# A change to a kernel

A Trainium2 kernel in raw Bass. Each change is traced through the code before it is run; then its result is given, and at the end why.

## The inputs

From the reference program:

~~~python
D_MODEL = 2048
BATCH = 1
SEQ = 256
DEPTH = 2
HEAD_DIM = 128
GRID_W = 64
BLOCK = 128
EPS = 1e-6
A_HEADS = 8
NA_ROWS = 8
NA_COLS = 16
B_Q_HEADS = 8
B_KV_HEADS = 2
AXIAL_THETA = 10000.0
C_Q_HEADS = 12
C_KV_HEADS = 4
C_WINDOW = 128
C_SIDE_BLOCKS = -(-C_WINDOW // BLOCK)
D_DILATIONS = ((128, 1), (512, 4), (2048, 16))
D_GROUPS = len(D_DILATIONS)
D_SLOTS = 4
D_Q_HEADS = D_GROUPS * D_SLOTS
ROPE_THETA = 500000.0
ROPE_DIMS = HEAD_DIM // 4
FFN_HIDDEN = ((-(-8 * D_MODEL // 3)) + 255) // 256 * 256
N_EVEN = (DEPTH + 1) // 2
N_ODD = DEPTH // 2
AB_IN = (3 * A_HEADS + B_Q_HEADS + 2 * B_KV_HEADS) * HEAD_DIM
AB_OUT = (A_HEADS + B_Q_HEADS) * HEAD_DIM
CD_IN = (C_Q_HEADS + 2 * C_KV_HEADS + D_Q_HEADS + 2 * D_SLOTS) * HEAD_DIM
CD_OUT = (C_Q_HEADS + D_SLOTS) * HEAD_DIM
kernel_name = "hybrid_natten_axial_window_dilated_encoder"
_drawn_inputs = setup_inputs
def setup_inputs(seed: int = 0) -> dict:
    key = jax.random.key(seed)
    ks = jax.random.split(key, 20)
    nrm = lambda k, shape, sc: jax.random.normal(k, shape, jnp.float32) * sc
    gain = lambda k, shape: 1.0 + 0.05 * jax.random.normal(k, shape, jnp.float32)
    return {
        "x": nrm(ks[0], (BATCH, SEQ, D_MODEL), 1.0),
        "attn_norm": gain(ks[1], (DEPTH, D_MODEL)),
        "ffn_norm": gain(ks[2], (DEPTH, D_MODEL)),
        "ab_w_in": nrm(ks[3], (N_EVEN, D_MODEL, AB_IN), D_MODEL ** -0.5),
        "ab_w_out": nrm(ks[4], (N_EVEN, AB_OUT, D_MODEL), AB_OUT ** -0.5),
        "a_q_norm": gain(ks[5], (N_EVEN, HEAD_DIM)),
        "a_k_norm": gain(ks[6], (N_EVEN, HEAD_DIM)),
        "a_rpb": nrm(ks[7], (N_EVEN, A_HEADS, 2 * NA_ROWS - 1, 2 * NA_COLS - 1), 0.5),
        "b_q_norm": gain(ks[8], (N_EVEN, HEAD_DIM)),
        "b_k_norm": gain(ks[9], (N_EVEN, HEAD_DIM)),
        "cd_w_in": nrm(ks[10], (N_ODD, D_MODEL, CD_IN), D_MODEL ** -0.5),
        "cd_w_out": nrm(ks[11], (N_ODD, CD_OUT, D_MODEL), CD_OUT ** -0.5),
        "c_q_norm": gain(ks[12], (N_ODD, HEAD_DIM)),
        "c_k_norm": gain(ks[13], (N_ODD, HEAD_DIM)),
        "c_sink": nrm(ks[14], (N_ODD, C_Q_HEADS), 0.5),
        "d_q_norm": gain(ks[15], (N_ODD, HEAD_DIM)),
        "d_k_norm": gain(ks[16], (N_ODD, HEAD_DIM)),
        "w_gate": nrm(ks[17], (DEPTH, D_MODEL, FFN_HIDDEN), D_MODEL ** -0.5),
        "w_up": nrm(ks[18], (DEPTH, D_MODEL, FFN_HIDDEN), D_MODEL ** -0.5),
        "w_down": nrm(ks[19], (DEPTH, FFN_HIDDEN, D_MODEL), FFN_HIDDEN ** -0.5),
    }
def setup_inputs(seed=0):
    import zlib
    import numpy as np
    out = dict(_drawn_inputs(seed))
    spreads = {}
    factors = {'attn_norm': 2.739,
     'a_q_norm': 5.45,
     'a_k_norm': 6.192,
     'b_q_norm': 8.0,
     'b_k_norm': 8.0,
     'c_q_norm': 8.0,
     'c_k_norm': 8.0,
     'c_sink': 8.0,
     'd_q_norm': 8.0,
     'd_k_norm': 8.0}
    for name, (base, spread) in spreads.items():
        noise = np.random.default_rng([zlib.crc32(name.encode()), seed]).standard_normal(out[name].shape)
        drawn = base * np.exp(spread * noise) if base else spread * noise
        out[name] = __import__('jax').numpy.asarray(drawn.astype(out[name].dtype))
    for name, factor in factors.items():
        out[name] = (out[name] * factor).astype(out[name].dtype)
    return out
~~~

## The kernel

This version passes the check below. Parts that the changes do not touch are left out, as marked.

~~~python
from contextlib import ExitStack
import concourse.bass as bass
from concourse import mybir
F32 = mybir.dt.float32
F32R = mybir.dt.float32r
BF16 = mybir.dt.bfloat16
ALU = mybir.AluOpType
ACT = mybir.ActivationFunctionType
AX = mybir.AxisListType
P = 128
SEQ = 256
TOK = SEQ // P
D_MODEL = 2048
FFN = 5632
DH = 128
N = 512
KC = D_MODEL // P
HC = FFN // P
XT = D_MODEL // N
HT = FFN // N
# ... lines 21 to 23 left out
RING = 4
LEAD = RING - 1
UC = 2
KU = KC // UC
assert KU % RING == 0
PAIRS = HC // 2
SEVEN = (((6, 9, 12, 15, 18), (5, 8, 11, 14)), ((6, 9, 12, 15, 18), (3, 6, 9, 12, 15, 18)))
SEVENS = [[(d, p) for d in range(2) for p in SEVEN[layer][d]] for layer in range(2)]
# ... lines 32 to 36 left out
TU = 2 * PAIRS
TWIN_END = [[[max(i for i, (tile, _) in enumerate(units) if tile == j) for j in range(2)] for units in twins]
            for twins in TWIN_UNITS]
SEVEN_END = [[2 * sevens[-1] + 1 for sevens in twins] for twins in SEVEN]
# ... lines 41 to 59 stand in the diff
COMBINE_AT = 2 * UP_SEVEN[-1] + 1 + RING
assert UP_TILES % 2 == 0
AB_TILES = [(8, "kv_b", 0), (6, "q_b", 0), (7, "q_b", 4), (0, "q_a", 0), (2, "k_a", 0), (4, "v_a", 0),
# ... lines 63 to 76 left out
OUT_UNITS = [(n, k) for half in range(2) for n in range(2) for k in range(4 * half, 4 * half + 4)]
# ... lines 78 to 143 left out
    for layer, (tiles, items, chunks) in enumerate(((AB_TILES, AB_ITEMS, AB_CHUNKS), (CD_TILES, CD_ITEMS, CD_CHUNKS))):
# ... lines 145 to 161 left out
        self.eng, self.sem, self.n = eng, sem, 0
# ... lines 163 to 166 left out
def encoder(nc, x, attn_gain, ffn_gain, ab_w_in, ab_w_out, a_gain, a_bias, b_gain, cd_w_in, cd_w_out,
            cd_gain, cd_gain_rot, sink, w_gate, w_up, w_down, ident, ident16, masks, axial, partial, out):
    ph, mixers, n_units = plan()
    with ExitStack() as ctx:
        def sb(name, shape, dt=F32, c=ctx):
            return c.enter_context(nc.sbuf_tensor(name, shape, dt))
        def sem(name):
            return ctx.enter_context(nc.semaphore(name))
# ... lines 175 to 202 left out
        with ExitStack() as norm:
            xt_hi = sb("xt_hi", [P, KC, SEQ], F32R, c=norm)
            xt_lo = sb("xt_lo", [P, KC, SEQ], F32R, c=norm)
# ... lines 206 to 209 left out
        a_raw = sb("a_raw", [P, UC, SEQ])
        s_hi = sb("s_hi", [P, 4, P], F32R)
        s_lo = sb("s_lo", [P, 4, P], F32R)
        w_raw = sb("w_raw", [P, RING, UC, N])
        w_hi = sb("w_hi", [P, RING, UC, N], F32R)
        w_lo = sb("w_lo", [P, RING, UC, N], F32R)
        stages = sb("stages", [P, 4, TOK, N])
        stage = [stages[:, k] for k in range(4)]
        with ExitStack() as down:
            rows_hi_sb = sb("rows_hi_sb", [P, 4, P], F32R, c=down)
            rows_lo_sb = sb("rows_lo_sb", [P, 4, P], F32R, c=down)
        probs = sb("probs", [P, 3, TOK, SEQ])
        turn_sb = sb("turn_sb", [P, 4, SEQ])
        with ExitStack() as mix:
# ... lines 224 to 226 left out
            with ExitStack() as cd:
                mask_c = sb("mask_c", [P, TOK, SEQ], BF16, c=cd)
# ... lines 229 to 236 stand in the diff
            kt_b = sb("kt_b", [P, 1, 4, TOK, 2, 32], c=ab)
            v_b = sb("v_b", [P, TOK, 2 * DH], c=ab)
# ... lines 239 to 260 left out
        ht_hi = sb("ht_hi", [P, HC, SEQ], F32R)
        ht_lo = sb("ht_lo", [P, HC, SEQ], F32R)
# ... lines 263 to 277 left out
        hi_ready = sem("hi_ready")
        lo_ready = sem("lo_ready")
# ... lines 280 to 316 left out
        stored = sem("stored")
        s_summed = sem("s_summed")
        s_hi_ready = sem("s_hi_ready")
        s_ready = sem("s_ready")
        t13_summed = sem("t13_summed")
        t24_summed = sem("t24_summed")
        th_ready = sem("th_ready")
        tl_ready = sem("tl_ready")
        seven_used = sem("seven_used")
        p1_copied = sem("p1_copied")
        combined = sem("combined")
# ... lines 328 to 332 left out
        extra_ready = sem("extra_ready")
        t2_summed = sem("t2_summed")
# ... lines 335 to 348 stand in the diff
        def only_bank(odd, which):
            return psum[:, (4 if odd else 0) + which, :]
        def plain_bank(d, j, tok):
            return bank_of(d == 0, j, tok)
# ... lines 353 to 365 stand in the diff
            return i + (layer * (UP_TILES + XT // 2) - UP_FIRST)
        def down_combination(layer, d):
            return (layer + 1) * UP_TILES + layer * XT // 2 + d
        def down_move(n):
            return mixers[0].move0 + len(mixers[0].qk_tiles) + 2 + HT + n
        def up_move(layer, i):
            return i + (mixers[layer].move0 + len(mixers[layer].qk_tiles) + 2)
        def up_unit(layer, i, idx):
            return i * UPU + (ph["up", layer]["u"] + idx)
        def turned_chunk(c):
            return turn_sb[:].rearrange("p a (t c i) -> p t a c i", t=TOK, c=4)[:, :, :, c, :]
        def twin_unit(layer, d, i):
            return ph["down", layer]["u"] + TU * d + i
# ... lines 379 to 455 left out
        def _(sp):
            def load(u, slot, src, c0, n, cols, first=False):
                if not first:
                    sp.wait_ge(lo_ready, u - RING + 1)
                rows = src[c0 * P:(c0 + n) * P, cols].rearrange("(c p) n -> p c n", p=P)
                sp.dma_start(w_raw[:, slot, 0:n, :], rows).then_inc(w_loaded[slot], 16)
            def load_first(cols):
                for c, loaded in enumerate((half_loaded, w_loaded[0])):
                    sp.dma_start(w_raw[:, 0, c, :], ab_w_in[c * P:c * P + P, cols]).then_inc(loaded, 16)
# ... lines 465 to 520 left out
            def move_probs(v):
                m = mixers[0]
                for n in range(AB_MOVED):
                    slot, use = n % 2, n // 2
                    if v == m.write_tick(n):
                        sp.wait_ge(probs_turned, n + 1)
                        if use:
                            sp.wait_ge(probs_landed[slot], 64 * use)
                        sp.dma_start(probs_dram[slot].rearrange("p b x -> p (b x)"),
                                     turned_probs(slot)).then_inc(probs_out[slot], 16)
                    if v == m.write_tick(n) + 2:
                        sp.wait_ge(probs_out[slot], 16 * (use + 1))
# ... lines 533 to 535 left out
                        for b in range(4):
                            rows = probs_dram[slot, :, b].rearrange("(a j) x -> j a x", a=4)
                            sp.dma_start(dst[32 * b:32 * b + 32], rows).then_inc(probs_landed[slot], 16)
# ... lines 539 to 618 left out
        def _(pe):
            def unit(u, slot, hi, lo, chunks, pair, use, first, last, other_banks=False):
                if isinstance(u, int) and u == 0:
                    for c, chunk in enumerate(chunks):
                        pe.wait_ge(*((half_lo, 1) if c == 0 else (lo_ready, 1)))
# ... lines 624 to 631 left out
                pe.wait_ge(lo_ready, u + 1)
# ... lines 633 to 655 left out
            def attention(layer, t):
                m = mixers[layer]
                for n, (kind, h, _, at, _) in enumerate(m.items):
                    if t == at:
# ... lines 660 to 662 left out
                        slot = 0 if kind == "d" else n % 3
# ... lines 664 to 721 left out
            for layer in range(2):
# ... lines 723 to 754 left out
                def seven_products(odd, u, slot, rows, p, sums, lows, s, rows_done, first, last):
                    a, b = slot, (slot + 1) % RING
                    t_hi_of, t_lo_of = sums[1], sums[2]
                    s_hi_of, s_lo_of = lows
                    pe.wait_ge(lo_ready, u + 1)
                    own(only_bank(odd, 0), rows, p, 0, 0, w_hi[:, a, 0, :], w_lo[:, a, 0, :], first, last)
                    mm = own(bank_of(odd, 0, 0), rows, p, 1, 0, w_hi[:, a, 1, :], w_lo[:, a, 1, :], False)
                    mm.then_inc(unit_used, 1)
                    pe.wait_ge(lo_ready, u + 2)
                    pe.wait_ge(s_ready, rows_done)
                    mm = three(bank_of(odd, 1, 0), s_hi_of[:, 3, :], s_lo_of[:, 3, :], w_hi[:, b, 1, :], w_lo[:, b, 1, :],
                               False)
                    mm.then_inc(unit_used, 1)
                    pe.wait_ge(tl_ready, s * 2 + 4)
                    for k, t, which in ((0, 0, 1), (2, 1, 3), (1, 2, 2)):
                        three(only_bank(odd, which), s_hi_of[:, k, :], s_lo_of[:, k, :], t_hi_of[:, t, :], t_lo_of[:, t, :],
                              first, last)
                    own(bank_of(odd, 0, 1), rows, p, 1, 1, t_hi_of[:, 3, :], t_lo_of[:, 3, :],
                        False).then_inc(seven_used, 1)
                def up_tile(i, odd, twin, first=False):
                    for idx, (j, p) in enumerate(UP_UNITS):
# ... lines 776 to 778 left out
                        elif idx == 0:
                            pe.wait_ge(acc_free[0], i * TOK + TOK * (pu["a"] - 1))
                            pe.wait_ge(acc_free[1], i * TOK + TOK * (pu["b"] - 1))
# ... lines 782 to 795 stand in the diff
                            for c in range(UC):
                                mm = own(bank_of(odd, j, tok), (xt_hi, xt_lo), p, c, tok, w_hi[:, idx % RING, c, :],
                                         w_lo[:, idx % RING, c, :], p == 0 and c == 0, idx == UP_END[j] and c == UC - 1)
# ... lines 799 to 808 left out
                def plain_unit(d, i, j, p):
                    if p == 0 and j == 0 and d:
                        pe.wait_ge(combined, down_combination(layer, d) + 1)
                    pe.wait_ge(lo_ready, twin_unit(layer, d, i) + 1)
                    for tok in range(TOK):
                        for c in range(UC):
                            mm = own(plain_bank(d, j, tok), (ht_hi, ht_lo), p, c, tok, w_hi[:, i % RING, c, :], w_lo[:, i % RING, c, :],
# ... lines 816 to 838 left out
        def _(act):
            def split(u, slot, n=UC, ring_full=True):
                act.wait_ge(w_loaded[slot], loads(u, slot))
                if ring_full:
                    act.wait_ge(unit_used, u - RING + 1)
                nc.scalar.activation(w_hi[:, slot, 0:n, :], w_raw[:, slot, 0:n, :], ACT.Copy).then_inc(hi_ready, 1)
# ... lines 845 to 870 left out
            def residual_hi(layer, name, n):
# ... lines 872 to 876 left out
                for half in range(2):
                    for c in range(2 * half, 2 * half + 2):
                        if moved(name, n):
                            dst = xt_hi[:, n * 4 + c, :].rearrange("p (t a i) -> p t a i", t=TOK, a=4)
                            src = residual_chunk(name, c)
                        else:
                            dst, src = chunk_of(xt_hi, n * 4, c), turn_sb[:, c, :]
                        ins = nc.scalar.activation(dst, src, ACT.Copy, scale=gain_of(gain, n * 4, c))
                    ins.then_inc(t_hi, 1)
            def store(n):
                dst = out.rearrange("(t p) n -> p t n", p=P)
                for tok in range(TOK):
                    act.wait_ge(added, TOK * n + tok + 1)
                    act.dma_start(dst[:, tok, n * N:n * N + N], stage[n % 2][:, tok, :]).then_inc(stored, 16)
            def split_lower(u, slot):
                act.wait_ge(w_loaded[slot], loads(u, slot))
                act.wait_ge(unit_used, u - RING + 1)
                nc.scalar.activation(w_hi[:, slot, 1, :], w_raw[:, slot, 1, :], ACT.Copy).then_inc(hi_ready, 1)
            def sums_hi(s, half, sums):
                raw, high, _ = sums
                act.wait_ge(seven_used, s + 1)
                act.wait_ge(t13_summed if half == 0 else t24_summed, s + 1)
                two = slice(2 * half, 2 * half + 2)
                nc.scalar.activation(high[:, two, :], raw[:, two, :], ACT.Copy).then_inc(th_ready, 1)
            def rows_hi(r, high, raw, s):
                if s is not None:
                    act.wait_ge(seven_used, s + 1)
                act.wait_ge(s_summed, r + 1)
                nc.scalar.activation(high, raw, ACT.Copy).then_inc(s_hi_ready, 1)
            def twin_tiles(layer):
                for d in range(XT // 2):
                    for i, (j, p) in enumerate(TWIN_UNITS[layer][d]):
                        u = twin_unit(layer, d, i)
                        seven = p in SEVEN[layer][d]
                        if seven and j == 1:
                            split_lower(u, i % RING)
                        else:
                            split(u, i % RING)
                        if d == 0:
                            finish_last(layer, i)
                        if layer == 0:
                            if TU * d + i in SSQ_AT:
                                residual_ssq(0, "down", SSQ_AT.index(TU * d + i))
                            if TU * d + i + 1 in PARTS_AT[:2]:
                                residual_hi(0, "down", PARTS_AT.index(TU * d + i + 1))
                        if seven and j == 0:
                            rows_hi(down_rows(layer, d, p), DOWN_S[layer][0][:], DOWN_S_RAW[layer], down_sum(layer, d, p))
                            for half in range(2):
                                sums_hi(down_sum(layer, d, p), half, DOWN_T[layer])
                        if i == SEVEN_END[layer][d] + LEAD:
                            act.wait_ge(seven_used, down_sum(layer, d, SEVEN[layer][d][-1]) + 2)
                            if d:
                                act.wait_ge(x_combined, 2 * layer + d)
                            nc.scalar.activation(stage[2][:, 0, :], seven_bank(d, 0), ACT.Copy).then_inc(p1_copied, 1)
# ... lines 931 to 937 left out
            def silu(layer, i, odd, twin):
                pu = ph["up", layer]
                if twin:
                    act.wait_ge(acc_free[0], i * 2 + (2 * pu["a"] + 2))
                elif i:
                    act.wait_ge(blocks_ready, up_move(layer, i - 1) + 1)
                for tok in range(TOK):
                    if not twin:
                        tok_done(0, tok, i + (pu["a"] + 1), up_unit(layer, i, UP_END[0] + 1))
                    src = stage[2][:, tok, :] if twin else bank_of(odd, 0, tok)
# ... lines 948 to 952 left out
            def hidden_hi(layer, i):
                act.wait_ge(landed, up_move(layer, i) * 64 + 64)
                for c in range(4):
                    dst = ht_hi[:, bass.ds(i * 4 + c, 1), :].rearrange("p c t -> p (c t)")
# ... lines 957 to 959 left out
            def finish_up(layer, i, odd, twin, idx, kind):
                if idx == (SILU_AT if twin else 1):
                    if isinstance(i, int) and i == 0:
                        act.wait_ge(rstd_ready, 2 * layer + 2)
                        act.wait_ge(x_stored, RES["down", layer] + 1)
                    silu(layer, i, odd, twin)
                if idx == kind[3] - 1:
                    hidden_hi(layer, i)
            def finish_last(layer, idx):
                finish_up(layer, HT - 1, False, True, idx, TENTH)
                if UPU + idx == NINTH[3] - 1:
                    hidden_hi(layer, HT - 2)
# ... lines 972 to 978 stand in the diff
                    if before is None:
                        if idx == LEAD + 2:
# ... lines 981 to 993 stand in the diff
                        act.wait_ge(seven_used, up_sum(layer, i, UP_QUADS - 1) + 2)
                        act.wait_ge(blocks_ready, up_move(layer, i - 1) + 1)
                        nc.scalar.activation(stage[2][:, 0, :], only_bank(odd, 0), ACT.Copy).then_inc(p1_copied, 1)
            def evacuate(layer, p):
# ... lines 998 to 1002 left out
                raw = stage[m.raw_stage(p)] if kind[0] in "qk" else None
                if kind[0] in "qk" and m.qk_rank[p] > 1:
                    act.wait_ge(blocks_ready, m.move0 + m.qk_rank[p] - 1)
                for tok in range(TOK):
# ... lines 1007 to 1009 left out
                    if kind == "kv_b":
                        nc.scalar.activation(v_b[:, tok, :], acc[:, 2 * DH:], ACT.Copy)
                        nc.scalar.activation(raw[:, tok, 0:2 * DH], acc[:, 0:2 * DH], ACT.Copy).then_inc(acc_free[0], 1)
                    elif kind[0] == "v":
                        dst = {"v_a": v_a, "v_c": v_c, "v_d": v_d}[kind][:, tok, h0 * DH:h0 * DH + N]
                        nc.scalar.activation(dst, acc, ACT.Copy, scale=scale).then_inc(acc_free[0], 1)
                    else:
                        nc.scalar.activation(raw[:, tok, :], acc, ACT.Copy, scale=scale).then_inc(acc_free[0], 1)
            def scale_first():
# ... lines 1019 to 1021 left out
                raw = stage[mixers[0].raw_stage(0)]
# ... lines 1023 to 1118 left out
            for layer in range(2):
                m, pi, po, pu, pd = mixers[layer], *(ph[s, layer] for s in ("in", "out", "up", "down"))
                for p in range(len(m.tiles)):
                    for k in range(KU):
# ... lines 1123 to 1127 left out
                        if u == 0:
                            act.wait_ge(half_loaded, 16)
                            nc.scalar.activation(w_hi[:, 0, 0, :], w_raw[:, 0, 0, :], ACT.Copy).then_inc(half_hi, 1)
                            input_hi(1)
                            act.wait_ge(w_loaded[0], 16)
                            nc.scalar.activation(w_hi[:, 0, 1, :], w_raw[:, 0, 1, :], ACT.Copy).then_inc(hi_ready, 1)
# ... lines 1134 to 1157 left out
                for i in range(len(OUT_UNITS)):
                    if i == LEAD:
                        evacuate(layer, len(m.tiles) - 1)
                    split(po["u"] + i, i % RING)
# ... lines 1162 to 1169 left out
                up_tile(layer, 1, True, True, FIRST)
                up_tile(layer, 2, False, True, TWIN)
                with act.Fori(0, (UP_LAST - 4) // 2) as j:
                    up_tile(layer, j * 2 + 3, True, True, TWIN, TWIN)
                    up_tile(layer, j * 2 + 4, False, True, TWIN, TWIN)
                up_tile(layer, UP_LAST - 1, True, True, TWIN, TWIN)
                up_tile(layer, UP_LAST, False, True, NINTH, TWIN)
                twin_tiles(layer)
            act.wait_ge(stored, 16 * TOK * (XT + 1))
        @block.vector
        def _(dve):
            step = Steps(dve, dve_step)
            nc.vector.memset(stage[3][:, 0, :], 0.0).then_inc(warm_ready, 1)
            def split(u, slot, n=UC):
                dve.wait_ge(hi_ready, u + 1)
                nc.vector.tensor_tensor(w_lo[:, slot, 0:n, :], w_raw[:, slot, 0:n, :],
                                        w_hi[:, slot, 0:n, :].bitcast(F32), ALU.subtract).then_inc(lo_ready, 1)
            def tok_done(pair, tok, uses, units):
                if tok == 0:
                    dve.wait_ge(acc_done[pair], uses)
                else:
                    dve.wait_ge(unit_used, units)
            def fill_to_xt(hi_count, bank, chunk, gain, gain_col):
                dve.wait_ge(t_hi, hi_count)
                for c in range(2):
                    hi = xt_hi[:, bass.ds(chunk + c, 1), :].rearrange("p c t -> p (c t)")
                    lo = xt_lo[:, bass.ds(chunk + c, 1), :].rearrange("p c t -> p (c t)")
                    ins = nc.vector.scalar_tensor_tensor(out=lo, in0=t_bank(bank)[:, c, :],
                                                         scalar=gain_x[:, gain, bass.ds(gain_col + c, 1)],
                                                         in1=hi.bitcast(F32), op0=ALU.mult, op1=ALU.subtract)
# ... lines 1200 to 1229 left out
            def residual_lo(layer, name, n):
# ... lines 1231 to 1235 left out
                for half in range(2):
                    dve.wait_ge(t_hi, n * 2 + (ph[name, layer]["th"] + half + 1))
# ... lines 1238 to 1312 left out
            def up_combine(layer, i, odd):
                c = up_combination(layer, i)
                dve.wait_ge(seven_used, up_sum(layer, i, UP_QUADS - 1) + 2)
                dve.wait_ge(blocks_ready, up_move(layer, i - 1) + 1)
                dve.wait_ge(p1_copied, c + 1)
                nc.vector.tensor_tensor(up_total, only_bank(odd, 2), stage[2][:, 0, :], ALU.add).then_inc(total_ready, 1)
                dve.wait_ge(total_ready, up_rank(layer, i) + 1)
                nc.vector.tensor_tensor(stage[3][:, 0, :], only_bank(odd, 1), up_total, ALU.add)
                nc.vector.tensor_tensor(stage[2][:, 1, :], only_bank(odd, 3), up_total, ALU.add).then_inc(extra_ready, 1)
# ... lines 1322 to 1376 left out
            def query_tile_work(layer, q, p, after):
                m = mixers[layer]
                kind = m.tiles[p][1]
                raw, spare = stage[m.raw_stage(p)], stage[2]
# ... lines 1381 to 1402 left out
            def key_tile_work(layer, q, p, after):
# ... lines 1404 to 1406 left out
                raw, spare = stage[m.raw_stage(p)], stage[2]
# ... lines 1408 to 1428 left out
            def attention(layer, t):
                m = mixers[layer]
                for n in m.pv:
                    kind, h, _, _, at = m.items[n]
                    if t == at + 1:
# ... lines 1434 to 1436 left out
                        nc.vector.tensor_tensor(by_parity(ht_lo[:, c, :], kind), o_view(kind),
                                                by_parity(ht_hi[:, c, :].bitcast(F32), kind),
                                                ALU.subtract).then_inc(ot_ready, 1)
# ... lines 1440 to 1444 left out
                for n, (kind, h, at, *_) in enumerate(m.items):
# ... lines 1446 to 1496 left out
                    if t == m.exp_tick(n) + 1:
# ... lines 1498 to 1508 left out
                        slot = 0 if kind == "d" else n % 3
# ... lines 1510 to 1527 left out
            def row_sums(r, p, rows, a_of, s_of):
                pair = slice(UC * p, UC * p + UC)
                if r:
                    dve.wait_ge(s_ready, r)
                step.then(nc.vector.tensor_tensor(a_of, rows[0][:, pair, :].bitcast(F32), rows[1][:, pair, :].bitcast(F32),
                                                  ALU.add))
                a11, a12, a21, a22 = (a_of[:, c, tok * P:tok * P + P] for tok in range(TOK) for c in range(UC))
                nc.vector.tensor_tensor(s_of[:, 2, :], a21, a11, ALU.subtract)
                step.then(nc.vector.tensor_tensor(s_of[:, 0, :], a21, a22, ALU.add))
                step.then(nc.vector.tensor_tensor(s_of[:, 1, :], s_of[:, 0, :], a11, ALU.subtract))
                nc.vector.tensor_tensor(s_of[:, 3, :], a12, s_of[:, 1, :], ALU.subtract).then_inc(s_summed, 1)
            def row_lows(r, raw, high, low):
                dve.wait_ge(s_hi_ready, r + 1)
                nc.vector.tensor_tensor(low, raw, high.bitcast(F32), ALU.subtract).then_inc(s_ready, 1)
            def loads(u, slot):
                if isinstance(u, int):
# ... lines 1544 to 1557 stand in the diff
                nc.vector.tensor_tensor(raw[:, 3, :], w_raw[:, a, 1, :], raw[:, 2, :], ALU.subtract).then_inc(t24_summed, 1)
                dve.wait_ge(t24_summed, s + 1)
            def sum_lows(s, sums):
                raw, high, low = sums
                for half in range(2):
                    dve.wait_ge(th_ready, s * 2 + (half + 1))
                    two = slice(2 * half, 2 * half + 2)
                    nc.vector.tensor_tensor(low[:, two, :], raw[:, two, :], high[:, two, :].bitcast(F32),
                                            ALU.subtract).then_inc(tl_ready, 1)
            def split_lower(u, b):
                dve.wait_ge(hi_ready, u + 1)
                nc.vector.tensor_tensor(w_lo[:, b, 1, :], w_raw[:, b, 1, :], w_hi[:, b, 1, :].bitcast(F32),
                                        ALU.subtract).then_inc(lo_ready, 1)
            def up_tile(layer, i, odd, twin, before, earlier=None):
                for idx, (j, p) in enumerate(UP_UNITS):
                    u = up_unit(layer, i, idx)
                    if before is None and idx == LEAD - 1:
                        residual_add(layer, "out", XT - 1)
                    if before:
# ... lines 1577 to 1583 stand in the diff
                        split(u, idx % RING)
                    if before is None:
                        if LEAD - 1 <= idx < LEAD + 3:
                            turn(layer, "out", XT - 1, idx - LEAD + 1)
# ... lines 1588 to 1603 stand in the diff
                def cols(j):
                    return slice((2 * d + j) * N, (2 * d + j) * N + N)
                dve.wait_ge(seven_used, down_sum(layer, d, SEVEN[layer][d][-1]) + 2)
# ... lines 1607 to 1619 left out
            def output_add(n):
# ... lines 1621 to 1624 left out
                for tok in range(TOK):
                    tok_done(0, tok, ph["down", 1]["a"] + n + 1, twin_unit(1, d, TWIN_END[1][d][j]) + 1)
                    nc.vector.tensor_tensor(stage[j][:, tok, :], plain_bank(d, j, tok), x_res[:, tok, n * N:n * N + N],
                                            ALU.add).then_inc(added, 1)
            def twin_tiles(layer):
                sums, rows_raw, rows_of = DOWN_T[layer], DOWN_S_RAW[layer], DOWN_S[layer]
                for d in range(XT // 2):
                    for i, (j, p) in enumerate(TWIN_UNITS[layer][d]):
                        at = TU * d + i
                        if d == 0:
                            finish_last(layer, i)
                        if layer == 1 and d == 1 and i == LEAD - 1:
                            output_add(1)
# ... lines 1638 to 1644 stand in the diff
                            if at in BLOCKS_AT:
                                residual_blocks(0, "down", BLOCKS_AT.index(at))
                            if 0 <= at - ADD_AT[2] < 4:
                                turn(0, "down", 2, at - ADD_AT[2])
# ... lines 1649 to 1663 stand in the diff
                        output_add(2 * d)
                if layer == 1:
                    output_add(XT - 1)
            for layer in range(2):
                m, pi, po, pu, pd = mixers[layer], *(ph[s, layer] for s in ("in", "out", "up", "down"))
                for p in range(len(m.tiles)):
                    for k in range(KU):
# ... lines 1671 to 1674 left out
                        if layer == 0 and p == 0 and k == 0:
                            dve.wait_ge(half_hi, 1)
                            nc.vector.tensor_tensor(w_lo[:, 0, 0, :], w_raw[:, 0, 0, :], w_hi[:, 0, 0, :].bitcast(F32),
                                                    ALU.subtract).then_inc(half_lo, 1)
                            input_lo(1)
                            dve.wait_ge(hi_ready, 1)
                            nc.vector.tensor_tensor(w_lo[:, 0, 1, :], w_raw[:, 0, 1, :], w_hi[:, 0, 1, :].bitcast(F32),
                                                    ALU.subtract).then_inc(lo_ready, 1)
# ... lines 1683 to 1732 left out
        def _(pool):
# ... lines 1734 to 1757 left out
            def keep_residual(layer, name):
                if name == "out":
                    for n in range(XT):
                        wait_residual(pool, layer, name, n)
                        nc.gpsimd.tensor_copy(x_res[:, :, n * N:n * N + N], stage[0][:]).then_inc(x_stored, 1)
                    return
                with pool.Fori(0, XT) as n:
                    wait_residual(pool, layer, name, n)
                    nc.gpsimd.tensor_copy(x_res[:, :, bass.ds(n * N, N)], stage[0][:]).then_inc(x_stored, 1)
# ... lines 1767 to 1775 left out
def rope_tables(pos, dims, theta):
    import numpy as np
    half = dims // 2
# ... lines 1779 to 1843 left out
~~~

## The check

Each version is built for the chip and then run in the instruction-level simulator with its race detector on. The run must end, and the outputs must be finite and agree with the reference within bounds. A version can fail by a data race, a semaphore race, a deadlock, NaN or inf, wrong values, a read of memory that it has not written, or a refusal by the build. The simulator fills memory that was never written with NaN and refuses most reads of bytes that still belong to an earlier tile.

## Change 1, to the kernel above

~~~diff
--- before.py
+++ after.py
@@ -41,19 +41,22 @@
 assert TU % RING == 0 and all(SEVEN_END[layer][d] < TWIN_END[layer][d][0] for layer in range(2) for d in range(2))
 ADD_AT = (TU - 1, TU + LEAD - 1, TU + TWIN_END[0][1][0] + LEAD)
 SSQ_AT = tuple(at + 3 for at in ADD_AT)
-BLOCKS_AT, OUT_AT, BACK_AT, PARTS_AT = (TU - 1, TU + 13), (TU + 5, TU + 18), (TU + 10, TU + 23), (TU + 12, TU + 26, 2 * TU - 1)
+BLOCKS_AT, OUT_AT, BACK_AT, PARTS_AT = (TU - 1, TU + 16), (TU + 6, TU + 24), (TU + 12, TU + 30), (TU + 15, TU + 33, 2 * TU - 1)
 UP_PAIRS = KU
 UP_PLAIN_END = 6
 UP_UNITS = [(j, p) for p in range(UP_PLAIN_END) for j in range(2)]
 UP_UNITS += [(j, p) for j in range(2) for p in range(UP_PLAIN_END, UP_PAIRS)]
 UPU = len(UP_UNITS)
 UP_END = [max(i for i, (tile, _) in enumerate(UP_UNITS) if tile == j) for j in range(2)]
-UP_SEVEN = (2, 5)
+UP_SEVEN = (1, 3, 5)
+UP_FIRST_SEVEN = UP_SEVEN[1:]
+UP_ROWS = UP_FIRST_SEVEN + UP_SEVEN[:1]
 UP_QUADS = len(UP_SEVEN)
 UP_FIRST, UP_LAST = 1, HT - 1
 UP_TILES = UP_LAST - UP_FIRST + 1
+UP_SUMS = UP_TILES * UP_QUADS + len(UP_FIRST_SEVEN) - UP_QUADS
 GATE_AT, SILU_AT, UP_AT = 1, 3, 4
-FIRST, TWIN = (3, 11, 14, 15), (12, UPU + 1, UPU + 6, UPU + 9)
+FIRST, TWIN = (3, 11, 14, 15), (12, UPU + 1, UPU + 4, UPU + 8)
 NINTH, TENTH = (12, UPU + 1, UPU + 4, UPU + 6), (8, 14, 20, 22)
 UP_KINDS = [FIRST] + [TWIN] * (UP_TILES - 2) + [NINTH, TENTH]
 assert len(UP_KINDS) == HT
@@ -229,8 +232,8 @@
                 mask_d = sb("mask_d", [P, TOK, 2, SEQ], BF16, c=cd)
         with ExitStack() as down:
             sums_raw = sb("sums_raw", [P, 4, N], c=down)
-        up_s_hi = sb("up_s_hi", [P, UP_QUADS, 4, P], F32R)
-        up_s_lo = sb("up_s_lo", [P, UP_QUADS, 4, P], F32R)
+        up_s_hi = sb("up_s_hi", [P, 2, 4, P], F32R)
+        up_s_lo = sb("up_s_lo", [P, 2, 4, P], F32R)
         with ExitStack() as ab:
             sb("ab_pad0", [P, KC, SEQ], c=ab)
             qt_b = sb("qt_b", [P, 2, TOK, 4, P], c=ab)
@@ -335,14 +338,13 @@
         up_t_raw = stages[:, 0:2].rearrange("p a t n -> p (a t) n")
         up_t_hi = ht_hi[:, HC - 8:HC, :].rearrange("p c t -> p (c t)").rearrange("p (k n) -> p k n", k=4)
         up_t_lo = ht_lo[:, HC - 8:HC, :].rearrange("p c t -> p (c t)").rearrange("p (k n) -> p k n", k=4)
-        up_a_raw = probs[:, 0]
-        up_s_raw = probs[:, 1].rearrange("p t k -> p (t k)").rearrange("p (k n) -> p k n", k=4)
         up_total = probs[:, 2].rearrange("p t k -> p (t k)")
         UP_T = (up_t_raw, up_t_hi, up_t_lo)
         half_xt = [t[:, KC // 2:, :].rearrange("p c t -> p (c t)").rearrange("p (k n) -> p k n", k=4) for t in (xt_hi, xt_lo)]
         DOWN_T = ((sums_raw[:], *half_xt), (t_raw[:], t_hi_sb[:], t_lo_sb[:]))
         DOWN_A = (stage[1][:, 0, :].rearrange("p (c t) -> p c t", c=UC), a_raw[:])
         DOWN_S_RAW = (stage[1][:, 1, :].rearrange("p (k n) -> p k n", k=4), s_raw[:])
+        UP_S = [(up_s_hi[:, 0], up_s_lo[:, 0]), (up_s_hi[:, 1], up_s_lo[:, 1]), (rows_hi_sb[:], rows_lo_sb[:])]
         DOWN_S = ((rows_hi_sb, rows_lo_sb), (s_hi, s_lo))
         def bank_of(odd, j, tok):
             return psum[:, (0 if odd else 4) + 2 * j + tok, :]
@@ -353,13 +355,15 @@
         def seven_bank(d, which):
             return only_bank(d == 0, which)
         def down_sum(layer, d, p):
-            return (layer + 1) * UP_TILES * UP_QUADS + layer * len(SEVENS[0]) + SEVENS[layer].index((d, p))
+            return (layer + 1) * UP_SUMS + layer * len(SEVENS[0]) + SEVENS[layer].index((d, p))
         def up_rows(layer, q):
             return layer * (UP_QUADS + len(SEVENS[0])) + q
         def down_rows(layer, d, p):
             return up_rows(layer, UP_QUADS) + SEVENS[layer].index((d, p))
         def up_sum(layer, i, q):
-            return i * UP_QUADS + (layer * (UP_TILES * UP_QUADS + len(SEVENS[0])) - UP_FIRST * UP_QUADS + q)
+            return i * UP_QUADS + (layer * (UP_SUMS + len(SEVENS[0])) + UP_SUMS - HT * UP_QUADS + q)
+        def up_sevens(i):
+            return UP_FIRST_SEVEN if isinstance(i, int) and i == UP_FIRST else UP_SEVEN
         def up_rank(layer, i):
             return i + (layer * UP_TILES - UP_FIRST)
         def up_combination(layer, i):
@@ -782,14 +786,14 @@
                             if twin or isinstance(i, int):
                                 done = up_combination(layer, i) if twin else up_combination(layer, UP_LAST + 1)
                                 pe.wait_ge(combined, done + 1)
-                        if twin and p in UP_SEVEN:
+                        if twin and p in up_sevens(i):
                             if j == 0:
-                                q = UP_SEVEN.index(p)
-                                if q == 0:
+                                q, first_seven = UP_SEVEN.index(p), p == up_sevens(i)[0]
+                                if first_seven:
                                     pe.wait_ge(acc_free[0], i * TOK + TOK * pu["a"])
                                     pe.wait_ge(acc_free[1], i * TOK + TOK * pu["b"])
-                                seven_products(odd, u, idx % RING, (xt_hi, xt_lo), p, UP_T, (up_s_hi[:, q], up_s_lo[:, q]),
-                                               up_sum(layer, i, q), up_rows(layer, UP_QUADS), q == 0, q == UP_QUADS - 1)
+                                seven_products(odd, u, idx % RING, (xt_hi, xt_lo), p, UP_T, UP_S[UP_ROWS.index(p)],
+                                               up_sum(layer, i, q), up_rows(layer, UP_QUADS), first_seven, q == UP_QUADS - 1)
                             continue
                         pe.wait_ge(lo_ready, u + 1)
                         for tok in range(TOK):
@@ -972,7 +976,7 @@
             def up_tile(layer, i, odd, twin, before, earlier=None):
                 for idx, (j, p) in enumerate(UP_UNITS):
                     u = up_unit(layer, i, idx)
-                    if twin and p in UP_SEVEN and j == 1:
+                    if twin and p in up_sevens(i) and j == 1:
                         split_lower(u, idx % RING)
                     else:
                         split(u, idx % RING)
@@ -981,13 +985,14 @@
                             residual_ssq(layer, "out", XT - 1)
                         if idx == LEAD + 3:
                             residual_hi(layer, "out", XT - 1)
-                        if idx in (10, 12):
-                            rows_hi(up_rows(layer, (idx - 10) // 2), up_s_hi[:, (idx - 10) // 2], up_s_raw, None)
+                        if idx in (10, 12, 14):
+                            r = (idx - 10) // 2
+                            rows_hi(up_rows(layer, r), UP_S[r][0], DOWN_S_RAW[0], None)
                     else:
                         finish_up(layer, i - 1, not odd, before != FIRST, idx, before)
                     if earlier and UPU + idx == earlier[3] - 1:
                         hidden_hi(layer, i - 2)
-                    if twin and p in UP_SEVEN and j == 0:
+                    if twin and p in up_sevens(i) and j == 0:
                         for half in range(2):
                             sums_hi(up_sum(layer, i, UP_SEVEN.index(p)), half, UP_T)
                     if twin and idx == COMBINE_AT:
@@ -1544,14 +1549,15 @@
                     return 16 * (u // RING + 1)
                 return u * (16 // RING) + 16 - (16 // RING) * slot
             def weight_sums(u, a, s, sums):
-                b = (a + 1) % RING
+                b = a + 1
                 raw = sums[0]
                 dve.wait_ge(w_loaded[a], loads(u, a))
                 dve.wait_ge(w_loaded[b], loads(u + 1, b))
                 dve.wait_ge(tl_ready, s * 2 + 2)
                 b12, b22 = w_raw[:, b, 0, :], w_raw[:, b, 1, :]
-                nc.vector.tensor_tensor(raw[:, 0, :], b12, w_raw[:, a, 0, :], ALU.subtract)
-                nc.vector.tensor_tensor(raw[:, 1, :], b12, b22, ALU.subtract).then_inc(t13_summed, 1)
+                b11_b22 = w_raw[:].rearrange("p r c n -> p (r c) n")[:, UC * a:UC * a + 4:3, :]
+                nc.vector.tensor_tensor(raw[:, 0:2, :], b12.unsqueeze(1).broadcast_to([P, 2, N]), b11_b22,
+                                        ALU.subtract).then_inc(t13_summed, 1)
                 dve.wait_ge(t13_summed, s + 1)
                 nc.vector.tensor_tensor(raw[:, 2, :], b22, raw[:, 0, :], ALU.subtract).then_inc(t2_summed, 1)
                 dve.wait_ge(t2_summed, s + 1)
@@ -1577,7 +1583,7 @@
                         finish_up(layer, i - 1, not odd, before != FIRST, idx, before)
                     if earlier and UPU + idx == earlier[3]:
                         hidden_lo(layer, i - 2)
-                    if twin and p in UP_SEVEN and j == 1:
+                    if twin and p in up_sevens(i) and j == 1:
                         sum_lows(up_sum(layer, i, UP_SEVEN.index(p)), UP_T)
                         split_lower(u, idx % RING)
                     else:
@@ -1588,16 +1594,16 @@
                         if idx == LEAD + 3:
                             residual_lo(layer, "out", XT - 1)
                             mean_square(2 * layer + 1)
-                        if idx in (10, 12):
+                        if idx in (10, 12, 14):
                             r = (idx - 10) // 2
-                            row_lows(up_rows(layer, r), up_s_raw, up_s_hi[:, r], up_s_lo[:, r])
-                        if idx in (8, 10):
+                            row_lows(up_rows(layer, r), DOWN_S_RAW[0], *UP_S[r])
+                        if idx in (8, 10, 12):
                             r = (idx - 8) // 2
-                            row_sums(up_rows(layer, r), UP_SEVEN[r], (xt_hi, xt_lo), up_a_raw, up_s_raw)
-                    if twin and j == 1 and p + 1 in UP_SEVEN:
+                            row_sums(up_rows(layer, r), UP_ROWS[r], (xt_hi, xt_lo), DOWN_A[0], DOWN_S_RAW[0])
+                    if twin and j == 0 and p in up_sevens(i):
                         if isinstance(i, int) and i == UP_FIRST:
                             dve.wait_ge(x_stored, RES["down", layer] + 1)
-                        weight_sums(u + 1, (idx + 1) % RING, up_sum(layer, i, UP_SEVEN.index(p + 1)), UP_T)
+                        weight_sums(u, idx % RING, up_sum(layer, i, UP_SEVEN.index(p)), UP_T)
                     if twin and idx == COMBINE_AT:
                         up_combine(layer, i, odd)
             def combine(layer, d):
@@ -1638,7 +1644,7 @@
                         if layer == 0 and at in ADD_AT:
                             residual_add(0, "down", ADD_AT.index(at))
                         u = twin_unit(layer, d, i)
-                        seven, next_seven = p in SEVEN[layer][d], p + 1 in SEVEN[layer][d]
+                        seven = p in SEVEN[layer][d]
                         if not seven or j == 0:
                             split(u, i % RING)
                         if layer == 0:
@@ -1649,15 +1655,13 @@
                             if at in PARTS_AT:
                                 residual_lo(0, "down", PARTS_AT.index(at))
                         if seven and j == 0:
+                            weight_sums(u, i % RING, down_sum(layer, d, p), sums)
                             row_lows(down_rows(layer, d, p), rows_raw, rows_of[0][:], rows_of[1][:])
                             sum_lows(down_sum(layer, d, p), sums)
                         if seven and j == 1:
                             split_lower(u, i % RING)
-                        if next_seven:
-                            if j == 0:
-                                row_sums(down_rows(layer, d, p + 1), p + 1, (ht_hi, ht_lo), DOWN_A[layer], rows_raw)
-                            else:
-                                weight_sums(u + 1, (i + 1) % RING, down_sum(layer, d, p + 1), sums)
+                        if p + 1 in SEVEN[layer][d] and j == 0:
+                            row_sums(down_rows(layer, d, p + 1), p + 1, (ht_hi, ht_lo), DOWN_A[layer], rows_raw)
                         if i == SEVEN_END[layer][d] + LEAD:
                             combine(layer, d)
                     if layer == 1:
~~~

### Trace

1. Hunks in order.
- Constants: BLOCKS_AT/OUT_AT/BACK_AT/PARTS_AT retimed; `UP_SEVEN = (1, 3, 5)`, `UP_FIRST_SEVEN = (3, 5)`, `UP_ROWS = (3, 5, 1)`, UP_QUADS 3, new UP_SUMS; TWIN retimed.
- Buffers: up_s_hi/up_s_lo shrink to two row sets. The third set is rows_hi_sb/rows_lo_sb. The raw rows move from probs[0], probs[1] to DOWN_A[0], DOWN_S_RAW[0], which lie in stage[1].
- Indices: down_sum and up_sum rebased on UP_SUMS; up_sevens(i) added.
- PE: seven products for up_sevens(i), with first_seven and UP_S.
- ACT: split_lower, rows_hi and sums_hi follow the new pairs; a third rows_hi at idx 14.
- DVE weight_sums: `b = a + 1`, two subtractions merged over a strided view.
- DVE up_tile: three row_sums and row_lows; weight_sums moves from the unit before a seven to the seven's own j == 0 unit, after its split.
- DVE twin_tiles: the same move of weight_sums.

2. Unit numbering. UP_PLAIN_END is 6, so p = 0..5 gives idx 2p + j; then 12, 13 (j = 0) and 14, 15 (j = 1). UPU = 16. The sevens sit at idx 2/3, 6/7 and 10/11, slots 2/3 each time. COMBINE_AT = 2*5 + 1 + 4 = 15, a valid idx and unchanged.

3. Is `b = a + 1` in range without the modulo? In up tiles a = 2, b = 3. In down tiles a seven whose pair starts at an even unit has a = 0 or 2, since TU is a multiple of RING. The full TWIN_UNITS list is left out, but SEVEN_END = 2 * last + 1 fixes that numbering for sevens. In range.

4. Merged subtraction. View "(r c)" has 8 rows. `UC * a:UC * a + 4:3` for a = 2 is 4:8:3, rows 4 and 7: slot 2 c 0 (b11) and slot 3 c 1 (b22). For a = 0 it is rows 0 and 3. The outputs are b12 - b11 and b12 - b22, as before. Shapes are [P, 2, N] on each operand, in SBUF on VectorE. t13_summed still rises once per seven. Values and legality hold.

5. Sum counts. HT = 11, UP_TILES = 10, UP_SUMS = 10*3 + 2 - 3 = 29. up_sum(0,1,1) = 3 + 29 - 33 + 1 = 0. up_sum(0,1,2) = 1. up_sum(0,2,0) = 6 - 4 + 0 = 2. up_sum(0,10,2) = 30 - 4 + 2 = 28. down_sum(0, first) = 29; SEVENS[0] has 9 entries, so it ends at 37. up_sum(1,1,1) = 38; its last is 66; down_sum(1, first) = 58 + 9 = 67. The numbering is contiguous.

6. Rows. At idx 8, 10, 12 row_sums r = 0, 1, 2 use p = 3, 5, 1. row_lows r runs at 10, 12, 14, each before the next row_sums in program order, and `dve.wait_ge(s_ready, r)` guards the raw overwrite. ACT's rows_hi at 10, 12, 14 waits on s_summed. UP_ROWS.index(p) on PE picks the matching pair; PE waits for s_ready up_rows(layer, 3). Counts agree.

7. Does rows_hi_sb collide with probs? Its stack closes before probs is created, so an overlap is plausible: rows_hi_sb, 4*128*4 = 2048 B, on probs[0], and rows_lo_sb on probs[1]. The raw rows have left those two, and up_total is probs[2]. The first down rows_hi waits seven_used >= 30, after PE's last up seven (28) read the third set. DOWN_S[0] reuse is thereby covered. Use of stage[1] by the tail of "out" lies in lines left out and stays undecided.

8. Does the later weight_sums deadlock? It waits for w_loaded[b] of unit u+1, whose load waits `lo_ready >= u - 2`; that is already true. ACT's sums_hi follows its split(u), and DVE gives t13_summed after its own split(u). No cycle shows.

9. Who may overwrite w_raw[a] while weight_sums reads it? The SP line is `sp.wait_ge(lo_ready, u - RING + 1)`. For the load of unit u+4, which goes back into slot a, that is lo_ready >= u + 1. DVE's split(u) ends in `.then_inc(lo_ready, 1)` and raises lo_ready to u + 1, since PE waits `lo_ready, u + 1` for unit u.

10. Old order: weight_sums(u + 1, ...) ran in the previous unit's trip, before the split of the seven's first unit. So lo_ready had not yet released slot a. The DVE reads preceded the increment.

11. New order, up tile, p = 3, idx 6, unit u, slot 2: `split(u, 2)` puts lo_ready at u + 1. Then weight_sums(u, 2) waits w_loaded[2], w_loaded[3] and tl_ready, and reads w_raw[:,2,0], w_raw[:,3,:], then in its third and last instruction `w_raw[:, a, 1, :]`. Meanwhile SP, released at u + 1, can start load(u+4), idx 10, slot 2, writing w_raw[:, 2, 0:2, :].

12. Does anything else hold load(u+4)? The printed load() has the one wait. None of t13_summed, t2_summed or t24_summed appears in it. The callers in lines 539 to 618 are left out, but the diff has no hunk in SP's section, and in the old order they needed no later wait than this. DVE's own waits hold DVE, not SP; a wait on w_loaded[a] for loads(u, a) does not stop the next load.

13. Could unit u+1's lo_ready matter instead? Slot 3 is protected: split_lower(u+1) comes after sum_lows, so load(u+5) waits for lo_ready u + 2. Only slot a is exposed.

14. Is the window real? weight_sums takes three fp32 two-input instructions of 1024, 512 and 512 elements with semaphore waits between, each at one element per cycle at best. The Trainium skill gives HWDGE about 0.6 µs to first byte; `(N+151)/0.96` gives about 1.2, 0.7 and 0.7 µs, so the last read can come after DMA bytes begin landing. With or without the overlap in time, the DMA write and the DVE reads have no order.

15. The down tiles repeat it: after split(u) comes weight_sums(u), then row_lows. A seven at i = 12 or 10 is exposed to load(u+4) the same way. The exposure recurs at every seven: p = 3 and p = 5 in tile 1, then three per tile.

16. Weighing: the numbering, view and aliasing of rows hold on the printed lines. The write by load(u+4) into w_raw slot a is unordered with weight_sums' reads, from the first seven of up tile 1 on. The race detector meets this before wrong sums could reach an output. Remaining doubt is an unseen extra wait in the SP callers. Forecast: data race.

Verdict before the run: it fails with a data race (chance of passing: 5 in 100).

### Result

The version failed with a data race.

~~~text
RaceCondition: Single-core race (core 0)
WRITE(w_raw) without proper synchronization with prior op READ(w_raw) which is DVE instruction #407, but this WRITE is only synchronized with DVE instructions through #406. The current op is SDMA packets on HWDGE queue of SP (qSPDynamicHW) engines 0,1,2,3,4,5,6,7,8,9,10,11,12,13,14,15 (#253 on engine 0).
Prior Instruction I-14428 : DVE TensorTensor wait:S[tl_ready]>=2 out=[dt.float32@stages_set:[[4096, 128], [1, 1024]]] in=[dt.float32@w_raw_set+3072:[[4096, 128], [0, 2], [1, 512]], dt.float32@w_raw_set+2048:[[4096, 128], [1536, 2], [1, 512]]] op=AluOpType.subtract  update:S[t13_summed]++1
Current Instruction I-508 :  SP DMACopy wait:S[lo_ready]>=127 out=[dt.float32@w_raw_set+2048:[[4096, 128], [512, 2], [1, 512]]] in=[dt.float32@in_w_gate_set+7209472:[[5632, 128], [720896, 2], [1, 512]]] queue=qSPDynamicHW mode=Copy oob_is_err=True cce_op=AluOpType.bypass single_packet=False ant_dge_precooked=True  update:S[w_loaded2]+=16
~~~

## Trying a fix

Steps 9 to 11 and 15 found it. `lo_ready >= 127` is the load of unit 130, so the seven is unit 126. `w_raw_set+2048`, slot 2, is still an input of `I-14428` at `tl_ready>=2`, s = 0. In both tiles `weight_sums` has to precede `split(u, ...)`, keeping the change's unit.

~~~diff
--- before.py
+++ after.py
@@ -1584,4 +1584,8 @@
                     if earlier and UPU + idx == earlier[3]:
                         hidden_lo(layer, i - 2)
+                    if twin and j == 0 and p in up_sevens(i):
+                        if isinstance(i, int) and i == UP_FIRST:
+                            dve.wait_ge(x_stored, RES["down", layer] + 1)
+                        weight_sums(u, idx % RING, up_sum(layer, i, UP_SEVEN.index(p)), UP_T)
                     if twin and p in up_sevens(i) and j == 1:
                         sum_lows(up_sum(layer, i, UP_SEVEN.index(p)), UP_T)
@@ -1601,8 +1605,4 @@
                             r = (idx - 8) // 2
                             row_sums(up_rows(layer, r), UP_ROWS[r], (xt_hi, xt_lo), DOWN_A[0], DOWN_S_RAW[0])
-                    if twin and j == 0 and p in up_sevens(i):
-                        if isinstance(i, int) and i == UP_FIRST:
-                            dve.wait_ge(x_stored, RES["down", layer] + 1)
-                        weight_sums(u, idx % RING, up_sum(layer, i, UP_SEVEN.index(p)), UP_T)
                     if twin and idx == COMBINE_AT:
                         up_combine(layer, i, odd)
@@ -1646,4 +1646,6 @@
                         u = twin_unit(layer, d, i)
                         seven = p in SEVEN[layer][d]
+                        if seven and j == 0:
+                            weight_sums(u, i % RING, down_sum(layer, d, p), sums)
                         if not seven or j == 0:
                             split(u, i % RING)
@@ -1656,5 +1658,4 @@
                                 residual_lo(0, "down", PARTS_AT.index(at))
                         if seven and j == 0:
-                            weight_sums(u, i % RING, down_sum(layer, d, p), sums)
                             row_lows(down_rows(layer, d, p), rows_raw, rows_of[0][:], rows_of[1][:])
                             sum_lows(down_sum(layer, d, p), sums)
~~~

`weight_sums` waits for its own `t24_summed` before `split(u, ...)` raises `lo_ready` to u + 1, so its reads and its wait on `w_loaded[a]` precede the refill. Its wait for unit u + 1 needs only a load released at `lo_ready >= u - 2`, so no cycle appears, and every count is unchanged. The remaining risk is a second fault in the retimed moves or the reuse of `stage[1]`, whose other users are partly left out. Chance of passing: 85 in 100.

The patched version passed the check.

By the printed lines the sums now end before `split(u, ...)` raises `lo_ready`, and the run reports no race; the patched version was not run on a chip. This cures the race at both printed `weight_sums` calls, though the run tests neither move alone. It gives up part of an overlap: the low half of the seven's first unit, and the PE products that wait for it, again follow the sums and the load of unit u + 1. The run ended, so the wait closed no cycle in it; the SP callers are left out, so the printed lines alone do not show this.

## Why change 1 failed

The deciding rule is that a wait orders a refill only after the reads that precede the increment it waits for. It follows from SP's wait on `lo_ready` and from the message, and agrees with the Trainium skill's architecture overview, which calls unsynchronised access a real hazard. In the first kernel `weight_sums(u + 1, ...)` came a unit before that increment. A chip could therefore read new weights; not run.

The trace in hindsight. The forecast was right. Steps 9 to 12 decided it.

Step 7 has one false statement: "PE's last up seven (28) read the third set". Sum 28 is p = 5, and `UP_ROWS.index(5)` is 1, so it reads `UP_S[1]`. The third set belongs to p = 1, last read in that layer by sum 26. The wait for `seven_used` 30 still covers it. Step 1 is also wrong that `up_s_hi` and `up_s_lo` shrink: with `UP_SEVEN = (2, 5)`, `UP_QUADS` was 2, so they held two row sets before as well. Neither slip bears on the race.

The result settles step 12's doubt about the left-out SP callers: the DMA carries the wait on `lo_ready`, and by the message no wait before it covered that DVE read. The patched version passes with the reuse of stage[1] that step 7 left open, though those lines remain unprinted.

To carry over. When reads of a ring slot are moved after another instruction on the same engine, find which semaphore increment releases the slot to the loader, and check that every moved read still comes before it or is covered by another wait of the loader.
